# A change to a kernel

A Trainium2 kernel in raw Bass. Each change is traced through the code before it is run; then its result is given, and at the end why.

## The inputs

From the reference program:

~~~python
D_MODEL = 1024
BATCH = 1
SEQ = 512
DEPTH = 1
CHUNK = 64
LEFT_CHUNKS = 8
BAND = LEFT_CHUNKS + 1
EPS = 1e-5
D_FF = 2816
SSD_HEADS = 16
SSD_HEAD_DIM = 64
SSD_INNER = SSD_HEADS * SSD_HEAD_DIM
SSD_GROUPS = 2
SSD_STATE = 128
CONV_WIDTH = 4
CONV_DIM = SSD_INNER + 2 * SSD_GROUPS * SSD_STATE
ATT_HEADS = 8
ATT_HEAD_DIM = 64
ATT_INNER = ATT_HEADS * ATT_HEAD_DIM
MAX_REL = 256
MIX_WIDTH = SSD_INNER + ATT_INNER
PROJ_DIM = SSD_INNER + CONV_DIM + SSD_HEADS + 3 * ATT_INNER
DEPTH_2 = 2
PLE_DIM = 256
N_A_LAYERS = DEPTH_2 // 2
N_B_LAYERS = DEPTH_2 - N_A_LAYERS
GDN_HEADS = 8
GDN_HEAD_DIM = 128
GDN_WIDTH = GDN_HEADS * GDN_HEAD_DIM
GDN_CHUNK = 64
SB_HEADS = 8
SB_HEAD_DIM = 128
SB_WIDTH = SB_HEADS * SB_HEAD_DIM
SB_BLOCK = 128
FFN_HIDDEN = -(-8 * D_MODEL // (3 * 256)) * 256
EPS_2 = 1e-6
_drawn_inputs = setup_inputs
def setup_inputs(seed=0):
    out = dict(first_inputs(seed))
    for name, value in second_inputs(seed + 1).items():
        if name != "x":
            out[name + "_2"] = value
    return out
def setup_inputs(seed=0):
    import zlib
    import numpy as np
    out = dict(_drawn_inputs(seed))
    spreads = {}
    factors = {'ffn1_norm': 3.893,
     'ssd_norm': 3.308,
     'rel_bias': 8.0,
     'ffn2_norm': 6.852,
     'ln_mix_2': 3.123,
     'ln_ffn_2': 3.433,
     'ln_ple_2': 8.0,
     'gdn_norm_2': 5.903,
     'kv_norm_2': 5.655,
     'k_norm_2': 8.0,
     'sb_q_norm_2': 8.0}
    for name, (base, spread) in spreads.items():
        noise = np.random.default_rng([zlib.crc32(name.encode()), seed]).standard_normal(out[name].shape)
        drawn = base * np.exp(spread * noise) if base else spread * noise
        out[name] = __import__('jax').numpy.asarray(drawn.astype(out[name].dtype))
    for name, factor in factors.items():
        out[name] = (out[name] * factor).astype(out[name].dtype)
    return out
~~~

## The kernel

This version passes the check below. Parts that the changes do not touch are left out, as marked.

~~~python
from contextlib import ExitStack, contextmanager
import numpy as np
import concourse.bass as bass
from concourse import mybir
F32, F32R = mybir.dt.float32, mybir.dt.float32r
ALU, ACT, AX = mybir.AluOpType, mybir.ActivationFunctionType, mybir.AxisListType
P = 128
T = 512
NB = T // P
# ... lines 10 to 16 stand in the diff
REL = 256
GDN_HEADS = 8
EPS_1, EPS_2 = 1e-5, 1e-6
UNIT = 8 * P
W_SLOTS, RAW_SLOTS = 4, 2
# ... lines 22 to 25 left out
    plan, at = {}, 0
# ... lines 27 to 34 left out
COL, N_COL = column_plan()
LEVELS = (1, 2, 4, 8, 16, 32, 64)
MASKS = ["ident", "ones", "upper", "strict", "neg_tri", "neg_ones"] + [f"merge{b}" for b in LEVELS]
def constant_tiles():
    s, r = np.meshgrid(np.arange(P), np.arange(P), indexing="ij")
    tiles = [s == r, s >= 0, r >= s, r > s, -(s >= r).astype(np.float32), -np.ones((P, P))]
# ... lines 41 to 43 left out
class Walk:
    def __init__(self):
        self.unit = 0
        self.bank = 0
# ... lines 48 to 50 left out
        self.tiles = 0
        self.sums = 0
        self.norms = 0
        self.mids = 0
        self.gated = 0
        self.hups = 0
# ... lines 57 to 62 stand in the diff
        self.unit += count
        self.bank += count
        self.group ^= 1
        return at
    def square_layer(self, units):
        at = (self.unit, self.bank, self.group, self.prev_bank, self.squares)
# ... lines 69 to 74 left out
def each(eng, count, body, first=0, begin=0):
    at, end = begin + first, begin + count
    for u in range(begin, at):
        body(0, u)
    laps = (end - at) // 4
    if laps >= 2:
        with eng.Fori(0, laps) as i:
            for j in range(at, at + 4):
                body(i, j)
        at += laps * 4
    for u in range(at, end):
        body(0, u)
def tile_at(t, u):
    if isinstance(u, int):
        return t[:, u, :]
    return t[:, bass.ds(u, 1), :].rearrange("p a t -> p (a t)")
def col_at(t, u, n=1):
    return t[:, u:u + n] if isinstance(u, int) else t[:, bass.ds(u, n)]
FFN_UNITS = sum(2 * n + 2 * (n // 2) for n in HALVES)
AT_MIXER1 = FFN_UNITS
AT_MIXER2 = 2 * FFN_UNITS + 33 + 12
GATE_UNIT, OUT_UNIT = 25, 33
# ... lines 97 to 102 stand in the diff
    def place_of(item):
        return GATE_UNIT + item[1] if item[0] == "gate" else OUT_UNIT + 4 * item[1] + item[2]
    mixer2 = [24] + list(range(24)) + [place_of(item) for pair in FILLS + (TAIL2,) for item in pair]
# ... lines 106 to 112 left out
    order = list(range(count))
# ... lines 114 to 119 left out
        self.eng, self.sem, self.n, self.turn = eng, sem, 0, 0
# ... lines 121 to 136 left out
def build(nc, units, x_t, p_t, vectors, constants, rel_table, out_t):
    base = (nc.sbuf_base + 31) // 32 * 32
    limit = nc.sbuf_usable_end
    KB = 1024
    def place(name, at, shape, dtype=F32):
        size = int(np.prod(shape[1:])) * 4
        assert base + at + size <= limit, (name, base + at + size, limit)
        return nc.alloc_sbuf_tensor_at(name, shape, dtype, offset=base + at)
    with ExitStack() as ctx:
        def sem(name):
            return ctx.enter_context(nc.semaphore(name))
        raw = place("raw", 0, [P, RAW_SLOTS, UNIT])
        w_hi = place("w_hi", 8 * KB, [P, W_SLOTS, UNIT], F32R)
        w_lo = place("w_lo", 24 * KB, [P, W_SLOTS, UNIT], F32R)
        h = place("h", 40 * KB, [P, DK, T])
        x_hi = place("x_hi", 56 * KB, [P, DK, T], F32R)
        x_lo = place("x_lo", 72 * KB, [P, DK, T], F32R)
        mid_hi = place("mid_hi", 88 * KB, [P, 12, T], F32R)
        mid_lo = place("mid_lo", 112 * KB, [P, 12, T], F32R)
        rstd = place("rstd", 136 * KB, [P, T])
        sum_sq = place("sum_sq", 138 * KB, [P, T])
        sq = place("sq", 140 * KB, [P, 2, T])
        vec = place("vec", 144 * KB, [P, N_COL])
        assert N_COL <= 320
        const = place("const", 144 * KB + 1280, [P, len(MASKS), P])
        sel = place("sel", 144 * KB + 1280 + len(MASKS) * P * 4, [P, 40], F32R)
        XG, MID_HI, MID_LO = 56 * KB, 88 * KB, 112 * KB
        M = 152 * KB
        mask = {name: const[:, i, :] for i, name in enumerate(MASKS)}
# ... lines 166 to 172 stand in the diff
        r_fin = place("r_fin", MID_HI + 46 * KB, [P, T])
        qk = place("qk", M, [P, 8, T])
        v_tok = place("v_tok", M + 16 * KB, [P, NB, T])
        toep = place("toep", M + 24 * KB, [P, ATT_HEADS, T])
        bc = place("bc", M + 40 * KB, [P, 4, T])
        cs_row = place("cs_row", M + 48 * KB, [SSD_HEADS, T])
# ... lines 179 to 233 left out
        ps = ctx.enter_context(nc.psum_tensor("ps", [P, 8, T], F32))
# ... lines 235 to 237 left out
        s_w = [sem(f"unit_loaded_{i}") for i in range(RAW_SLOTS)]
        s_whi = sem("w_hi_ready")
        s_wlo = sem("w_lo_ready")
        s_used = sem("units_used")
        s_bank = sem("square_result_ready")
        s_free = sem("banks_free")
# ... lines 244 to 246 left out
        s_xlo = sem("x_lo_ready")
# ... lines 248 to 250 left out
        s_act1 = sem("gate_activated")
        s_prod = sem("gated_ready")
        s_mhi = sem("mid_hi_ready")
        s_mlo = sem("mid_lo_ready")
        s_dve = sem("vector_steps")
        s_act = sem("scalar_steps")
        s_hup = sem("h_updated")
        s_p = sem("p_loaded")
# ... lines 259 to 273 stand in the diff
            if w.norms == 0:
                pe.wait_ge(s_const2, 16)
            pe.wait_ge(s_sum, 8 * (w.norms + 1))
            nc.tensor.matmul(ps[:, bank, :], ones, sum_sq[:, :], start=True, stop=True).then_inc(s_msum, 1)
        def pe_column_layer(pe, w, count, after_first=None, x_hi=x_hi, x_lo=x_lo, sum_after=0):
            n0, b0, g = w.column_layer(count)
            def body(i, j):
                u, slot = i * 4 + j, (n0 + j) % W_SLOTS
                pe.wait_ge(s_wlo, n0 + u + 1)
                pe.wait_ge(s_free, b0 + u + 1)
                for k in range(DK):
                    if j == 0:
                        pe.wait_ge(s_xlo, w.tiles - DK + k + 1)
                    hi, lo = w_hi[:, slot, k * P:(k + 1) * P], w_lo[:, slot, k * P:(k + 1) * P]
                    out = ps[:, 4 * g + j % 4, :]
                    nc.tensor.matmul(out, hi, x_hi[:, k, :], start=(k == 0), stop=False)
                    nc.tensor.matmul(out, hi, x_lo[:, k, :], start=False, stop=False)
                    last = nc.tensor.matmul(out, lo, x_hi[:, k, :], start=False, stop=(k == DK - 1))
                last.then_inc(s_used, 1)
                if j == sum_after and after_first is not None:
                    after_first(4 * (g ^ 1))
            each(pe, count, body, first=sum_after + 1)
        def pe_square_half(pe, w, tiles, rhs, ready):
            n0, b0, g, prev, _ = w.square_layer(tiles // 2)
            for kp in range(tiles // 2):
                slot = (n0 + kp) % W_SLOTS
                pe.wait_ge(s_wlo, n0 + kp + 1)
                if kp == 0:
                    pe.wait_ge(s_free, prev + 4)
                for k2 in range(2):
                    k = 2 * kp + k2
                    ready(k)
                    r_hi, r_lo = rhs(k)
                    for m in range(4):
                        at = k2 * T + m * P
                        hi, lo = w_hi[:, slot, at:at + P], w_lo[:, slot, at:at + P]
                        out = ps[:, 4 * g + m, :]
                        nc.tensor.matmul(out, hi, r_hi, start=(k == 0), stop=False)
                        nc.tensor.matmul(out, hi, r_lo, start=False, stop=False)
                        last = nc.tensor.matmul(out, lo, r_hi, start=False, stop=(k == tiles - 1))
                        if k == tiles - 1 and m < 3:
                            last.then_inc(s_bank, 1)
                last.then_inc(s_used, 1)
        def wait_square(eng, layer, units_, m):
# ... lines 318 to 320 left out
            else:
                eng.wait_ge(s_used, n0 + units_)
        def act_round(act, i, n):
# ... lines 324 to 330 stand in the diff
            c = COL[gain][0] if gain else None
# ... lines 332 to 338 stand in the diff
                if squares:
                    if w.sums >= 2:
# ... lines 341 to 343 left out
                if gain == "final_mix":
# ... lines 345 to 347 left out
                    nc.scalar.activation(sq2[:, m % 2, :], h[:, m, :], ACT.Square, scale=vec[:, f:f + 1]).then_inc(s_sq2, 1)
        def dve_prep(dve, w, tiles, gain, squares=True, x_hi=x_hi, x_lo=x_lo):
            for m in tiles:
                if gain:
                    c = COL[gain][0] + m
                    dve.wait_ge(s_xhi, w.tiles + 1)
                    nc.vector.scalar_tensor_tensor(out=x_lo[:, m, :], in0=h[:, m, :], scalar=vec[:, c:c + 1],
                                                   in1=x_hi[:, m, :].bitcast(F32), op0=ALU.mult, op1=ALU.subtract).then_inc(s_xlo, 1)
                    w.tiles += 1
                if squares:
# ... lines 358 to 360 left out
                    else:
                        dve.wait_ge(s_sum, w.sums)
                        nc.vector.tensor_tensor(sum_sq[:, :], sum_sq[:, :], sq[:, m % 2, :], ALU.add).then_inc(s_sum, 1)
                    w.sums += 1
                if gain == "final_mix":
# ... lines 366 to 368 left out
                    else:
                        dve.wait_ge(s_sum2, m)
                        nc.vector.tensor_tensor(sum2[:, :], sum2[:, :], sq2[:, m % 2, :], ALU.add).then_inc(s_sum2, 1)
        def act_rstd(act, w, bank, eps):
            act.wait_ge(s_msum, w.norms + 1)
            nc.scalar.activation(rstd[:, :], ps[:, bank, :], ACT.Ln, bias=eps, scale=1.0 / D).then_inc(s_lnv, 1)
# ... lines 375 to 457 stand in the diff
                wait_square(dve, layer, units_, m)
                t = 4 * side + m
                nc.vector.scalar_tensor_tensor(out=h[:, t, :], in0=ps[:, 4 * layer[2] + m, :], scalar=scale, in1=h[:, t, :],
                                               op0=ALU.mult, op1=ALU.add).then_inc(s_free, 1)
                if prep and m:
                    dve_prep(dve, w, [t - 1], gain)
            if prep:
                dve_prep(dve, w, [4 * side + 3], gain)
# ... lines 466 to 489 left out
        s_col = sem("columns_ready")
        s_totp = sem("totals_in_psum")
# ... lines 492 to 498 stand in the diff
        s_dmin = sem("diagonal_exponents_ready")
        s_m = sem("decayed_cb_ready")
# ... lines 501 to 516 left out
        PAIR = {p_: n_ for n_, p_ in enumerate(pairs())}
# ... lines 518 to 520 left out
        def score_bank(ib):
            bank, at = ((1, 3 * P), (2, 0), (1, 0), (0, 0))[ib]
# ... lines 523 to 525 left out
        def pe_mixer1(pe, w):
            w.tiles += DK
            n0, b0, g = w.column_layer(9)
# ... lines 529 to 562 left out
            def values(p):
# ... lines 564 to 568 left out
                for a in range(NB):
                    first = PAIR[a, a]
# ... lines 571 to 589 left out
            def x_turn(m):
# ... lines 591 to 595 left out
                for a in range(NB):
                    last = nc.tensor.transpose(ps[:, XTURN, a * P:(a + 1) * P], xs[:, m, a * P:(a + 1) * P], ident)
# ... lines 598 to 604 stand in the diff
                    pe.wait_ge(s_conv, 11)
                else:
                    pe.wait_ge(s_dec, x - 1)
                nc.tensor.matmul(ps[:, SPREAD[x % 2], :], sel[0:64 + SSD_HEADS, x:x + 1].to_broadcast([64 + SSD_HEADS, P]), cs_parts[:, :],
                                 start=True, stop=True).then_inc(s_csb, 1)
            def y_pair(m):
                bank = Y_BANK[m % 2]
                pe.wait_ge(s_m, 2 * m + 2)
                pe.wait_ge(s_xdt, m + 1)
                if m == 0:
                    pe.wait_ge(s_mlo, mids + 4)
# ... lines 616 to 619 left out
                for a in range(NB):
                    for j in range(2):
                        slot, rows = (2 * m + j) % 4, slice(64 * j, 64 * j + 64)
                        last = nc.tensor.matmul(ps[rows, bank, a * P:(a + 1) * P], xdt[:, slot, a, :], decay[:, slot, a, :],
                                                start=(a == 0), stop=(a == NB - 1), skip_group_check=True)
                    for j in range(2):
                        slot, rows = (2 * m + j) % 4, slice(64 * j, 64 * j + 64)
# ... lines 627 to 1083 left out
        N_QKV = 25
# ... lines 1085 to 1139 left out
        LEVEL, MOVED, SETUP, SPARE = (1, 2), (3, 0), (4, 5), (6, 7)
# ... lines 1141 to 1144 left out
        SUM_BANK = (4, 5, 6, 7)
# ... lines 1146 to 1166 left out
        def level_out(j, part, b, c=None, side=None):
# ... lines 1168 to 1424 left out
        def act_mixer2(act, w, gain):
            n0, b0, g = w.column_layer(N_QKV)
            act_ahead(act, n0, 0, 0)
            act.wait_ge(s_msum, w.norms + 1)
            nc.scalar.activation(r_fin[:, :], ps[:, 4, :], ACT.Ln, bias=EPS_1, scale=1.0 / D).then_inc(s_lnv, 1)
# ... lines 1430 to 1438 stand in the diff
                x = 2 * p + j
                act.wait_ge(s_gbc, x + 1)
# ... lines 1441 to 1447 left out
                nc.scalar.activation(wide(gw["eg"][j]), ps[:, SETUP[j], :], ACT.Exp).then_inc(s_gem, 1)
            def norms(b):
# ... lines 1450 to 1452 left out
                scale = (128.0, 128.0 * EPS_2) if b < 2 else (1.0, EPS_2)
                bank = SUM_BANK[2 * (b % 2)]
# ... lines 1455 to 1579 left out
            layers = [w.square_layer(2), w.square_layer(2)]
# ... lines 1581 to 1589 left out
            for side in range(2):
                act_round(act, 0, n_t + 2 + side + AHEAD)
                act_prep(act, w, range(4 * side, 4 * side + 4), gain, lambda m: act.wait_ge(s_free, layers[side][1] + m % 4 + 5))
        def dve_mixer2(dve, w, ch, gain):
            n0, b0, g = w.column_layer(N_QKV)
            ch.step(nc.vector.memset(g_row[:, :], 0.0))
            nc.vector.memset(g_parts[:, :].bitcast(F32), 0.0)
            dve.wait_ge(s_rfin, 1)
            dve.wait_ge(s_msum2, 1)
# ... lines 1599 to 1605 stand in the diff
            wc = COL["gdn_conv"][0]
            def conv_tile(c, u, begin=0, end=5):
                out, cv = ps[:, u % 4, :], cv2[:, c % 4, :]
                tap = lambda q: vec[:, wc + 4 * c + q:wc + 4 * c + q + 1]
                if begin == 0:
                    dve.wait_ge(s_used, n0 + u + 1)
# ... lines 1612 to 1637 left out
                nc.vector.tensor_tensor(wide(gw["at"][j]), ps[:, SETUP[j], :], wide(gw["dm"][j]), ALU.mult).then_inc(s_gin, 1)
# ... lines 1639 to 1820 left out
        def pool_mixer2(pool, w, split_to):
# ... lines 1822 to 1837 left out
            for p in range(4):
                for n in range(6):
# ... lines 1840 to 1863 left out
                    if n == 5:
                        split_to(first + AHEAD + 3 * p + 2)
            split_to(first + AHEAD + 12)
            w.unit += 12
            w.square_layer(2)
            w.square_layer(2)
        s_gact = sem("embedding_gate_activated")
# ... lines 1871 to 1877 stand in the diff
            w.norms += 1
        def act_embed(act, w, gain):
            w.plo += 2
# ... lines 1881 to 1883 left out
            n0, b0, g = w.column_layer(8)
            act_ahead(act, n0, 0, 0)
            act_rstd(act, w, 4 * (g ^ 1), EPS_2)
            for u in range(8):
                if u:
                    act_ahead(act, n0, 0, u)
                act.wait_ge(s_free, b0 + u + 5)
                nc.scalar.activation(ff_gate[:, u % 2, :], ff_gate[:, u % 2, :], ACT.Sigmoid).then_inc(s_gact, 1)
                if gain is not None:
                    if u:
                        act_prep(act, w, [u - 1], gain, lambda m: act.wait_ge(s_hup, w.hups + m + 1), x_hi=mid_hi)
# ... lines 1895 to 1897 left out
        def dve_embed(dve, w, ch, gain):
# ... lines 1899 to 1904 left out
            n0, b0, g = w.column_layer(8)
# ... lines 1906 to 2323 left out
        def _(sp):
            def load(i, n, at=None):
                at = n if at is None else at
                unit = units[at] if isinstance(i, int) else units[bass.ds(i * 2 + at, 1), :, :].rearrange("a p n -> (a p) n")
                sp.dma_start(raw[:, n % 2, :], unit).then_inc(s_w[n % 2], 16)
            sp.dma_start(vec[:, :], vectors[:, :]).then_inc(s_const, 16)
            load(0, 0)
            for part in range(4):
                rows = slice(2 * part * P, 2 * (part + 1) * P)
                sp.dma_start(h[:, 2 * part:2 * part + 2, :], x_t[rows, :].rearrange("(k p) t -> p k t", p=P)).then_inc(s_x[part], 16)
                if part == 1:
                    load(0, 1)
            sp.wait_ge(s_wlo, 1)
# ... lines 2337 to 2357 stand in the diff
                sp.dma_start(out_t[rows, :].rearrange("(k p) t -> p k t", p=P), h[:, 2 * part:2 * part + 2, :]).then_inc(s_out, 16)
            sp.wait_ge(s_out, 64)
        @block.gpsimd
        def _(pool):
# ... lines 2362 to 2373 stand in the diff
                    w.column_layer(2 * tiles)
                    w.square_layer(tiles // 2)
# ... lines 2376 to 2380 left out
            ffn_walk()
            split_to(NREAL + AHEAD)
# ... lines 2383 to 2391 stand in the diff
            pe_mixer2(pe, w)
            pe_ffn(pe, w)
# ... lines 2394 to 2399 left out
        def _(act):
# ... lines 2401 to 2403 left out
            act_prep(act, w, range(4), "ffn1_norm", lambda m: act.wait_ge(s_x[m // 2], 16), squares=False)
            act_round(act, 0, 1)
# ... lines 2406 to 2442 stand in the diff
    from concourse import mybir as _mybir
    from concourse.bass_utils import run_bass_kernel_spmd as _run
# ... lines 2445 to 2453 left out
    def ffn_units(gate, up, down):
        parts, at = [], 0
        for tiles in HALVES:
            cols = slice(at * P, (at + tiles) * P)
# ... lines 2458 to 2481 left out
    vec = np.zeros((P, N_COL), np.float32)
    def put(name, block):
        at, n = COL[name]
# ... lines 2485 to 2512 left out
~~~

## The check

Each version is built for the chip and then run in the instruction-level simulator with its race detector on. The run must end, and the outputs must be finite and agree with the reference within bounds. A version can fail by a data race, a semaphore race, a deadlock, NaN or inf, wrong values, a read of memory that it has not written, or a refusal by the build. The simulator fills memory that was never written with NaN and refuses most reads of bytes that still belong to an earlier tile. The race detector takes semaphore waits and drains, with what follows from them, as order. Queue order serves between TensorE's matmuls and transposes, except in the row-tile case below; on another engine it does not order a compute instruction's write after an earlier compute instruction's read, whatever the distance. It also counts as data races, when nothing orders them, two engines on one PSUM bank and 32-partition quadrant, reads included; two matmuls from different row tiles of one tiling mode into one bank and quadrant; and two Pool instructions in which different Q7 cores both read or both write the same 16 partitions, the cores being counted from each operand's start partition. A wait on an engine's compute instruction covers its earlier compute instructions. Most reads of SBUF or PSUM bytes last written under another tensor's name are refused, padding included.

## Change 1, to the kernel above

~~~diff
--- before.py
+++ after.py
@@ -10,7 +10,9 @@
 D = 1024
 DK = D // P
 D_FF = 2816
-HALVES = (12, 10)
+HALVES = (6, 6, 6, 4)
+STRASSEN = (((4,), (0, 2, 4), (0, 2, 4), (0, 2)),) + (((2, 4), (0, 2, 4), (0, 2, 4), (0, 2)),) * 3
+HT = T // 2
 CONV = 4
 SSD_HEADS, SSD_DIM = 16, 64
 ATT_HEADS, ATT_DIM = 8, 64
@@ -57,6 +59,7 @@
         self.plo = 0
         self.batches = 0
         self.squared = 0
+        self.ffn = 0
     def column_layer(self, count):
         at = (self.unit, self.bank, self.group)
         self.prev_bank = self.bank
@@ -97,6 +100,17 @@
 FILLS = ((("gate", 0), ("gate", 1), ("gate", 2)), (("gate", 3), ("gate", 4), ("gate", 5)),
          (("out", 0, 0), ("out", 1, 0), ("gate", 6)), (("gate", 7), ("out", 0, 1), ("out", 1, 1)))
 AT_MIXER3 = AT_MIXER2 + 41 + FFN_UNITS + 10
+FFN_AT = (0, AT_MIXER1 + 45, AT_MIXER2 + 41, AT_MIXER3 + 32)
+def strassen_units():
+    gates = []
+    for start, layers in zip(FFN_AT, STRASSEN):
+        n = start
+        for tiles, picked in zip(HALVES, layers):
+            gates += [n + 2 * t for t in picked]
+            n += 3 * tiles
+    return gates
+S_GATES = strassen_units()
+S_OF = {n + side: x for x, n in enumerate(S_GATES) for side in range(2)}
 SB_FILLS = ((("v", 0), ("v", 1)), (("v", 2), ("v", 3)), (("out", 0, 0), ("out", 1, 0)), (("out", 0, 1), ("out", 1, 1)))
 TAIL2 = (("out", 0, 2), ("out", 1, 2), ("out", 0, 3), ("out", 1, 3))
 def unit_order(count):
@@ -166,7 +180,15 @@
         ident, ones = mask["ident"], mask["ones"]
         ff_gate = place("ff_gate", M, [P, 2, T])
         ff_up = place("ff_up", M + 4 * KB, [P, 2, T])
-        p_f = place("p_f", M + 8 * KB, [P, 2, T])
+        p_f = place("p_f", M + 48 * KB, [P, 2, T])
+        x_part = place("x_part", M, [P, 8, HT])
+        t_at = ((M + 8 * KB, M + 12 * KB), (MID_HI + 12 * KB, MID_LO + 12 * KB))
+        t_sum = [[place(f"t_sum{r}{i}", at, [P, 2, T]) for i, at in enumerate(t_at[r])] for r in range(2)]
+        t_lo = [[place(f"t_lo{r}{i}", at, [P, 2, T], F32R) for i, at in enumerate(t_at[r])] for r in range(2)]
+        t_hi = [place(f"t_hi{r}", M + (16 + 8 * r) * KB, [P, 4, T], F32R) for r in range(2)]
+        sx_sum = place("sx_sum", M + 32 * KB, [P, 4, 4, HT])
+        sx_lo = place("sx_lo", M + 32 * KB, [P, 4, 4, HT], F32R)
+        sx_hi = [place(f"sx_hi{i}", at + 16 * KB, [P, 2, 4, HT], F32R) for i, at in enumerate((MID_HI, MID_LO))]
         p_part = place("p_part", M + 16 * KB, [P, DK, T])
         sq2 = place("sq2", M + 16 * KB, [P, 2, T])
         sum2 = place("sum2", MID_HI + 44 * KB, [P, T])
@@ -259,15 +281,19 @@
         s_phi = sem("p_hi_ready")
         s_plo = sem("p_lo_ready")
         s_out = sem("out_written")
-        s_zero = sem("zeros_ready")
-        s_fold = sem("final_and_mix_gains_multiplied")
+        s_begun = sem("zeros_gains_and_selectors_ready")
         s_sq2 = sem("final_squares_ready")
         s_sum2 = sem("final_squares_summed")
         s_msum2 = sem("final_sum_over_features_ready")
-        s_rfin = sem("final_rstd_ready")
+        s_rfin = sem("final_rstd_and_mix_rstd_steps")
         s_var2 = sem("final_variance_ready")
-        s_ln2 = sem("final_log_variance_ready")
-        s_rmix = sem("mix_rstd_ready")
+        s_xpart = sem("x_parts_and_their_sums_hi_ready")
+        s_xsum = sem("x_sums_and_their_lo_ready")
+        s_tsum = sem("weight_sums_ready")
+        s_thi = sem("weight_sums_hi_ready")
+        s_tlo = sem("weight_sums_lo_ready")
+        s_prd = sem("strassen_products_ready")
+        s_sv = sem("strassen_steps")
         N_UNITS = units.shape[0]
         NREAL = N_UNITS - 4
         def pe_norm_sum(pe, w, bank):
@@ -324,7 +350,13 @@
             act.wait_ge(s_w[n % RAW_SLOTS], i * 32 + 16 * (n // RAW_SLOTS + 1))
             if n >= W_SLOTS:
                 act.wait_ge(s_used, i * 4 + (n + 1 - W_SLOTS))
-            nc.scalar.activation(w_hi[:, n % W_SLOTS, :], raw[:, n % RAW_SLOTS, :], ACT.Copy).then_inc(s_whi, 1)
+            begin = T if n - 1 in S_GATES else 0
+            nc.scalar.activation(w_hi[:, n % W_SLOTS, begin:], raw[:, n % RAW_SLOTS, begin:], ACT.Copy).then_inc(s_whi, 1)
+            if begin:
+                x = S_OF[n]
+                for part in range(2):
+                    act.wait_ge(s_tsum, 4 * x + 3 + part)
+                    nc.scalar.activation(t_hi[x % 2][:, 2 * part:2 * part + 2, :], t_sum[x % 2][part][:, :, :], ACT.Copy).then_inc(s_thi, 1)
         def act_ahead(act, n0, i, j):
             act_round(act, i, n0 + j + AHEAD)
         def act_prep(act, w, tiles, gain, ready, squares=True, x_hi=x_hi):
@@ -332,7 +364,7 @@
             for m in tiles:
                 ready(m)
                 if gain == "final_mix" and m == 0:
-                    act.wait_ge(s_fold, 1)
+                    act.wait_ge(s_begun, 2)
                 if gain:
                     nc.scalar.activation(x_hi[:, m, :], h[:, m, :], ACT.Copy, scale=vec[:, c + m:c + m + 1]).then_inc(s_xhi, 1)
                     w.tiles += 1
@@ -375,83 +407,257 @@
             act.wait_ge(s_lnv, w.norms + 1)
             nc.scalar.activation(rstd[:, :], rstd[:, :], ACT.Exp, scale=-0.5).then_inc(s_rstd, 1)
             w.norms += 1
+        def pe_strassen(pe, x, n, need, lent, g):
+            a, b, c = ps[:, 4 * g, 0:HT], ps[:, 4 * g + 1, 0:HT], ps[:, 4 * (g ^ 1) + 3, 0:HT]
+            gate, up, r = n % W_SLOTS, (n + 1) % W_SLOTS, x % 2
+            def product(out, slot, at, moving, start, done):
+                for k in range(4):
+                    cols = slice((at + k) * P, (at + k + 1) * P)
+                    hi, lo = w_hi[:, slot, cols], w_lo[:, slot, cols]
+                    m_hi, m_lo = moving(k)
+                    nc.tensor.matmul(out, hi, m_hi, start=(start and k == 0), stop=False, skip_group_check=True)
+                    nc.tensor.matmul(out, hi, m_lo, start=False, stop=False, skip_group_check=True)
+                    last = nc.tensor.matmul(out, lo, m_hi, start=False, stop=(k == 3), skip_group_check=True)
+                last.then_inc(done, 1)
+            def sum_product(out, i, moving, start):
+                for k in range(4):
+                    cols = slice(k * P, (k + 1) * P)
+                    hi, lo = t_hi[r][:, i, cols], t_lo[r][i // 2][:, i % 2, cols]
+                    m_hi, m_lo = moving(k)
+                    nc.tensor.matmul(out, hi, m_hi, start=(start and k == 0), stop=False, skip_group_check=True)
+                    nc.tensor.matmul(out, hi, m_lo, start=False, stop=False, skip_group_check=True)
+                    last = nc.tensor.matmul(out, lo, m_hi, start=False, stop=(k == 3), skip_group_check=True)
+                last.then_inc(s_prd, 1)
+            def plain(k0, begin):
+                return lambda k: (x_hi[:, k0 + k, begin:begin + HT], x_lo[:, k0 + k, begin:begin + HT])
+            def summed(i):
+                return lambda k: (sx_hi[k // 2][:, k % 2, i, :], sx_lo[:, k, i, :])
+            pe.wait_ge(s_wlo, n + 1)
+            pe.wait_ge(s_free, need)
+            product(a, gate, 0, plain(0, 0), True, s_prd)
+            pe.wait_ge(s_tlo, 2 * x + 1)
+            pe.wait_ge(s_free, need + 1)
+            sum_product(b, 1, summed(1), True)
+            pe.wait_ge(s_free, lent)
+            sum_product(c, 0, summed(0), True)
+            pe.wait_ge(s_tlo, 2 * x + 2)
+            pe.wait_ge(s_sv, 7 * x + 2)
+            sum_product(b, 2, summed(2), False)
+            product(a, gate, 4, plain(4, 0), False, s_used)
+            pe.wait_ge(s_sv, 7 * x + 3)
+            sum_product(b, 3, plain(4, HT), False)
+            pe.wait_ge(s_wlo, n + 2)
+            pe.wait_ge(s_sv, 7 * x + 4)
+            product(c, up, 4, summed(3), False, s_used)
         def pe_ffn(pe, w, sum_after=0):
             for half, tiles in enumerate(HALVES):
                 if half == 0:
                     w.tiles += DK
-                    pe_column_layer(pe, w, 2 * tiles, lambda bank: pe_norm_sum(pe, w, bank), sum_after=sum_after)
-                    w.norms += 1
-                else:
-                    pe_column_layer(pe, w, 2 * tiles)
+                n0, b0, g = w.column_layer(2 * tiles)
+                picked = STRASSEN[w.ffn][half]
+                for t in range(tiles):
+                    if t in picked:
+                        x = S_OF[n0 + 2 * t]
+                        if half == 0:
+                            pe.wait_ge(s_xsum, 15 * w.ffn + 15)
+                        pe_strassen(pe, x, n0 + 2 * t, b0 + 2 * t + 1, b0 + max(2 * t + 2, 4), g)
+                        continue
+                    for u in (2 * t, 2 * t + 1):
+                        slot = (n0 + u) % W_SLOTS
+                        pe.wait_ge(s_wlo, n0 + u + 1)
+                        pe.wait_ge(s_free, b0 + u + 1)
+                        for k in range(DK):
+                            if half == 0 and u == 0:
+                                pe.wait_ge(s_xlo, w.tiles - DK + k + 1)
+                            hi, lo = w_hi[:, slot, k * P:(k + 1) * P], w_lo[:, slot, k * P:(k + 1) * P]
+                            out = ps[:, 4 * g + u % 4, :]
+                            nc.tensor.matmul(out, hi, x_hi[:, k, :], start=(k == 0), stop=False)
+                            nc.tensor.matmul(out, hi, x_lo[:, k, :], start=False, stop=False)
+                            last = nc.tensor.matmul(out, lo, x_hi[:, k, :], start=False, stop=(k == DK - 1))
+                        last.then_inc(s_used, 1)
+                        if half == 0 and u == sum_after:
+                            pe_norm_sum(pe, w, 4 * (g ^ 1))
+                            w.norms += 1
                 mids = w.mids
+                pe.wait_ge(s_free, b0 + 2 * picked[-1] + 6)
                 for side in range(2):
                     pe_square_half(pe, w, tiles, lambda k: (mid_hi[:, k, :], mid_lo[:, k, :]),
                                    lambda k: pe.wait_ge(s_mlo, mids + k + 1))
                 w.mids += tiles
-        def act_ffn(act, w, eps, gain, load_p=None, early=0):
+            w.ffn += 1
+        def act_x_parts(act, w, own):
+            c = COL[own][0]
+            for k in range(4):
+                nc.scalar.activation(x_part[:, 2 * k, :], h[:, k, 0:HT], ACT.Copy, scale=vec[:, c + k:c + k + 1]).then_inc(s_xpart, 1)
+                nc.scalar.activation(x_part[:, 2 * k + 1, :], h[:, 4 + k, HT:T], ACT.Copy, scale=vec[:, c + 4 + k:c + 5 + k]).then_inc(s_xpart, 1)
+        def act_x_sums(act, w):
+            for i in range(2):
+                act.wait_ge(s_xsum, 15 * w.ffn + 9 + 2 * i + 2)
+                nc.scalar.activation(sx_hi[i][:, :, :, :].rearrange("p a b t -> p (a b t)"),
+                                     sx_sum[:, 2 * i:2 * i + 2, :, :].rearrange("p a b t -> p (a b t)"), ACT.Copy).then_inc(s_xpart, 1)
+        def act_ffn(act, w, eps, own, gain, load_p=None, late=False):
+            act_x_parts(act, w, own)
             for half, tiles in enumerate(HALVES):
                 n0, b0, g = w.column_layer(2 * tiles)
-                ahead = early if half == 0 else 0
-                for u in range(ahead):
-                    act_ahead(act, n0, 0, u)
+                picked = STRASSEN[w.ffn][half]
+                ahead = 0
                 if half == 0:
-                    act_rstd(act, w, 4 * (g ^ 1), eps)
+                    ahead = 3
+                    act_ahead(act, n0, 0, 0)
+                    act_x_sums(act, w)
+                    act_ahead(act, n0, 0, 1)
+                    if late:
+                        act_ahead(act, n0, 0, 2)
+                        act_rstd(act, w, 4 * (g ^ 1), eps)
+                    else:
+                        act_rstd(act, w, 4 * (g ^ 1), eps)
+                        act_ahead(act, n0, 0, 2)
                     if load_p is not None:
                         act.dma_start(p_f[:, :, :], p_t[load_p].rearrange("(k p) t -> p k t", p=P)).then_inc(s_p, 16)
                 mids, gated = w.mids, w.gated
-                def body(i, j):
-                    if j >= ahead:
-                        act_ahead(act, n0, i, j)
-                    pair, done = j // 2 % 2, i * 2 + j // 2
-                    if j % 2 == 0:
-                        act.wait_ge(s_free, i * 4 + (b0 + j + 5))
-                        nc.scalar.activation(ff_gate[:, pair, :], ff_gate[:, pair, :], ACT.Silu).then_inc(s_act1, 1)
-                    else:
-                        act.wait_ge(s_prod, gated + done + 1)
-                        nc.scalar.activation(tile_at(mid_hi, done), ff_up[:, pair, :], ACT.Copy).then_inc(s_mhi, 1)
-                each(act, 2 * tiles, body, first=max(1, ahead))
-                if half == 1 and load_p is not None:
+                for t in range(tiles):
+                    pair = t % 2
+                    if 2 * t >= ahead:
+                        act_ahead(act, n0, 0, 2 * t)
+                    act.wait_ge(s_free, b0 + 2 * t + 5)
+                    nc.scalar.activation(ff_gate[:, pair, :], ff_gate[:, pair, :], ACT.Silu).then_inc(s_act1, 1)
+                    if 2 * t + 1 >= ahead:
+                        act_ahead(act, n0, 0, 2 * t + 1)
+                    act.wait_ge(s_prod, gated + t + 1)
+                    product = ps[:, 4 * (g ^ 1) + 3, :] if t in picked else ff_up[:, pair, :]
+                    nc.scalar.activation(mid_hi[:, t, :], product, ACT.Copy).then_inc(s_mhi, 1)
+                if half == 3 and load_p is not None:
                     act.wait_ge(s_p, 16 * (w.plo // 2 + 1))
                     for k in range(2):
-                        nc.scalar.activation(mid_hi[:, 10 + k, :], p_f[:, k, :], ACT.Copy).then_inc(s_phi, 1)
+                        nc.scalar.activation(mid_hi[:, 4 + k, :], p_f[:, k, :], ACT.Copy).then_inc(s_phi, 1)
                 w.mids += tiles
                 w.gated += tiles
                 for side in range(2):
                     layer = w.square_layer(tiles // 2)
                     for kp in range(tiles // 2):
                         act_ahead(act, layer[0], 0, kp)
-                    if half == 1:
+                    if half == 3:
                         act_prep(act, w, range(4 * side, 4 * side + 4), gain,
                                  lambda m: act.wait_ge(s_free, layer[1] + m % 4 + 5))
-        def dve_ffn(dve, w, scale, gain, split_p=False):
+            w.ffn += 1
+        def dve_weight_sums(dve, x):
+            n, r = S_GATES[x], x % 2
+            gate, up = raw[:, n % RAW_SLOTS, :], raw[:, (n + 1) % RAW_SLOTS, :]
+            t1, t2 = t_sum[r][0][:, 0, :], t_sum[r][0][:, 1, :]
+            t3, t4 = t_sum[r][1][:, 0, :], t_sum[r][1][:, 1, :]
+            for unit in (n, n + 1):
+                dve.wait_ge(s_w[unit % RAW_SLOTS], 16 * (unit // RAW_SLOTS + 1))
+            if x >= 2:
+                dve.wait_ge(s_used, S_GATES[x - 2] + 2)
+            nc.vector.tensor_tensor(t1, up[:, 0:T], gate[:, 0:T], ALU.subtract).then_inc(s_tsum, 1)
+            nc.vector.tensor_tensor(t3, up[:, 0:T], up[:, T:2 * T], ALU.subtract).then_inc(s_tsum, 1)
+            dve.wait_ge(s_tsum, 4 * x + 1)
+            nc.vector.tensor_tensor(t2, up[:, T:2 * T], t1, ALU.subtract).then_inc(s_tsum, 1)
+            dve.wait_ge(s_tsum, 4 * x + 3)
+            nc.vector.tensor_tensor(t4, gate[:, T:2 * T], t2, ALU.subtract).then_inc(s_tsum, 1)
+        def dve_x_sums(dve, w, own):
+            c, f = COL[own][0], w.ffn
+            for k in range(4):
+                dve.wait_ge(s_xpart, 10 * f + 2 * k + 2)
+                gain = vec[:, c + k:c + k + 1]
+                nc.vector.scalar_tensor_tensor(out=sx_sum[:, k, 0, :], in0=h[:, k, HT:T], scalar=gain, in1=x_part[:, 2 * k + 1, :],
+                                               op0=ALU.mult, op1=ALU.add).then_inc(s_xsum, 1)
+                nc.vector.scalar_tensor_tensor(out=sx_sum[:, k, 2, :], in0=h[:, k, HT:T], scalar=gain, in1=x_part[:, 2 * k, :],
+                                               op0=ALU.mult, op1=ALU.subtract).then_inc(s_xsum, 1)
+            dve.wait_ge(s_xsum, 15 * f + 8)
+            nc.vector.tensor_tensor(sx_sum[:, :, 1, :], sx_sum[:, :, 0, :], x_part[:, 0:8:2, :], ALU.subtract).then_inc(s_xsum, 1)
+            dve.wait_ge(s_xsum, 15 * f + 9)
+            for k in range(4):
+                nc.vector.scalar_tensor_tensor(out=sx_sum[:, k, 3, :], in0=h[:, 4 + k, 0:HT], scalar=vec[:, c + 4 + k:c + 5 + k],
+                                               in1=sx_sum[:, k, 1, :], op0=ALU.mult, op1=ALU.subtract).then_inc(s_xsum, 1)
+        def dve_x_sums_lo(dve, w):
+            for i in range(2):
+                dve.wait_ge(s_xpart, 10 * w.ffn + 8 + i + 1)
+                nc.vector.tensor_tensor(sx_lo[:, 2 * i:2 * i + 2, :, :].rearrange("p a b t -> p (a b t)"),
+                                        sx_sum[:, 2 * i:2 * i + 2, :, :].rearrange("p a b t -> p (a b t)"),
+                                        sx_hi[i][:, :, :, :].rearrange("p a b t -> p (a b t)").bitcast(F32), ALU.subtract).then_inc(s_xsum, 1)
+        def dve_ffn(dve, w, scale, own, gain, split_p=False):
+            dve_x_sums(dve, w, own)
             for half, tiles in enumerate(HALVES):
                 n0, b0, g = w.column_layer(2 * tiles)
+                picked = STRASSEN[w.ffn][half]
                 if half == 0:
                     dve.wait_ge(s_rstd, w.norms + 1)
                     w.norms += 1
                 mids, gated = w.mids, w.gated
-                def body(i, j):
-                    u, pair, done = i * 4 + j, j // 2 % 2, i * 2 + j // 2
+                def plain(t):
+                    pair, u = t % 2, 2 * t
                     dve.wait_ge(s_used, n0 + u + 1)
-                    if j % 2 == 0:
-                        nc.vector.tensor_tensor(ff_gate[:, pair, :], ps[:, 4 * g + j % 4, :], rstd[:, :], ALU.mult).then_inc(s_free, 1)
+                    nc.vector.tensor_tensor(ff_gate[:, pair, :], ps[:, 4 * g + u % 4, :], rstd[:, :], ALU.mult).then_inc(s_free, 1)
+                    if half == 0 and t == picked[0] - 2:
+                        dve_weight_sums(dve, S_OF[n0 + 2 * picked[0]])
+                    if half == 0 and t == 0:
+                        dve_x_sums_lo(dve, w)
+                    dve.wait_ge(s_used, n0 + u + 2)
+                    nc.vector.tensor_tensor(ff_up[:, pair, :], ps[:, 4 * g + u % 4 + 1, :], rstd[:, :], ALU.mult).then_inc(s_free, 1)
+                    dve.wait_ge(s_act1, gated + t + 1)
+                    dve.wait_ge(s_free, b0 + u + 6)
+                    nc.vector.tensor_tensor(ff_up[:, pair, :], ff_up[:, pair, :], ff_gate[:, pair, :], ALU.mult).then_inc(s_prod, 1)
+                def plain_lo(t):
+                    dve.wait_ge(s_mhi, mids + t + 1)
+                    nc.vector.tensor_tensor(mid_lo[:, t, :], ff_up[:, t % 2, :], mid_hi[:, t, :].bitcast(F32), ALU.subtract).then_inc(s_mlo, 1)
+                def strassen_first(t):
+                    x = S_OF[n0 + 2 * t]
+                    a, b = ps[:, 4 * g, 0:HT], ps[:, 4 * g + 1, 0:HT]
+                    p1, u2 = ff_gate[:, 0, 0:HT], ff_up[:, 0, 0:HT]
+                    dve.wait_ge(s_prd, 5 * x + 1)
+                    nc.vector.tensor_copy(p1, a).then_inc(s_sv, 1)
+                    dve.wait_ge(s_prd, 5 * x + 2)
+                    dve.wait_ge(s_sv, 7 * x + 1)
+                    nc.vector.tensor_tensor(u2, b, p1, ALU.add).then_inc(s_sv, 1)
+                def strassen_rest(t):
+                    n = n0 + 2 * t
+                    x = S_OF[n]
+                    b, c, d, e = ps[:, 4 * g + 1, 0:HT], ps[:, 4 * (g ^ 1) + 3, 0:HT], ps[:, 4 * (g ^ 1) + 3, HT:T], ps[:, 4 * g, HT:T]
+                    gate, up = ps[:, 4 * g, :], ps[:, 4 * (g ^ 1) + 3, :]
+                    p1, u2, u3 = ff_gate[:, 0, 0:HT], ff_up[:, 0, 0:HT], ff_up[:, 0, HT:T]
+                    dve.wait_ge(s_prd, 5 * x + 4)
+                    nc.vector.tensor_tensor(u3, b, p1, ALU.add).then_inc(s_sv, 1)
+                    dve.wait_ge(s_sv, 7 * x + 3)
+                    nc.vector.tensor_tensor(d, c, u3, ALU.add).then_inc(s_sv, 1)
+                    if t + 2 in picked:
+                        dve_weight_sums(dve, x + 1)
+                    dve.wait_ge(s_prd, 5 * x + 5)
+                    nc.vector.tensor_tensor(e, b, p1, ALU.add).then_inc(s_sv, 1)
+                    dve.wait_ge(s_sv, 7 * x + 5)
+                    nc.vector.tensor_tensor(ff_gate[:, 0, :], gate, rstd[:, :], ALU.mult).then_inc(s_free, 1)
+                    dve.wait_ge(s_used, n + 2)
+                    nc.vector.tensor_tensor(c, c, u2, ALU.add).then_inc(s_sv, 1)
+                    dve.wait_ge(s_sv, 7 * x + 6)
+                    nc.vector.tensor_tensor(up, up, rstd[:, :], ALU.mult).then_inc(s_sv, 1)
+                    dve.wait_ge(s_act1, gated + t + 1)
+                    dve.wait_ge(s_sv, 7 * x + 7)
+                    nc.vector.tensor_tensor(up, up, ff_gate[:, 0, :], ALU.mult).then_inc(s_prod, 1)
+                    dve.wait_ge(s_mhi, mids + t + 1)
+                    nc.vector.tensor_tensor(mid_lo[:, t, :], up, mid_hi[:, t, :].bitcast(F32), ALU.subtract).then_inc(s_mlo, 1)
+                    dve.wait_ge(s_mlo, mids + t + 1)
+                    dve.sem_inc(s_free, 1)
+                for t in range(tiles):
+                    if t in picked:
+                        strassen_first(t)
+                        if t and t - 1 not in picked:
+                            plain_lo(t - 1)
+                        strassen_rest(t)
                     else:
-                        nc.vector.tensor_tensor(ff_up[:, pair, :], ps[:, 4 * g + j % 4, :], rstd[:, :], ALU.mult).then_inc(s_free, 1)
-                        dve.wait_ge(s_act1, gated + done + 1)
-                        dve.wait_ge(s_free, b0 + u + 5)
-                        nc.vector.tensor_tensor(ff_up[:, pair, :], ff_up[:, pair, :], ff_gate[:, pair, :], ALU.mult).then_inc(s_prod, 1)
-                        dve.wait_ge(s_mhi, mids + done + 1)
-                        nc.vector.tensor_tensor(tile_at(mid_lo, done), ff_up[:, pair, :], tile_at(mid_hi, done).bitcast(F32),
-                                                ALU.subtract).then_inc(s_mlo, 1)
-                each(dve, 2 * tiles, body)
-                if half == 1 and split_p:
+                        plain(t)
+                        if t + 1 not in picked:
+                            plain_lo(t)
+                if half == 3 and split_p:
                     dve.wait_ge(s_phi, w.plo + 2)
                     for k in range(2):
-                        nc.vector.tensor_tensor(mid_lo[:, 10 + k, :], p_f[:, k, :], mid_hi[:, 10 + k, :].bitcast(F32), ALU.subtract).then_inc(s_plo, 1)
+                        nc.vector.tensor_tensor(mid_lo[:, 4 + k, :], p_f[:, k, :], mid_hi[:, 4 + k, :].bitcast(F32), ALU.subtract).then_inc(s_plo, 1)
                 w.mids += tiles
                 w.gated += tiles
                 for side in range(2):
-                    dve_add_to_h(dve, w, tiles // 2, side, scale, gain, half == 1)
+                    dve_add_to_h(dve, w, tiles // 2, side, scale, gain, half == 3)
+                    if side == 0 and half < 3:
+                        dve_weight_sums(dve, S_OF[n0 + 3 * tiles])
+            w.ffn += 1
         def dve_add_to_h(dve, w, units_, side, scale, gain, prep=True):
             layer = w.square_layer(units_)
             for m in range(4):
@@ -492,7 +698,6 @@
         s_tot = sem("totals_ready")
         s_bias = sem("decay_biases_ready")
         s_csb = sem("cumsum_broadcast")
-        s_sel = sem("row_selectors_ready")
         s_csp = sem("cumsum_parts_ready")
         s_gpt = sem("gdn_row_parts_ready")
         s_dec = sem("decay_ready")
@@ -598,7 +803,7 @@
                 last.then_inc(s_xtp, 1)
             def broadcast(x):
                 if x == 0:
-                    pe.wait_ge(s_sel, 1)
+                    pe.wait_ge(s_begun, 3)
                     pe.wait_ge(s_csp, 3)
                     pe.wait_ge(s_pt, 24)
                 elif x == 1:
@@ -1430,9 +1635,9 @@
             act.wait_ge(s_lnv, w.norms + 1)
             nc.scalar.activation(r_fin[:, :], r_fin[:, :], ACT.Exp, scale=-0.5).then_inc(s_rfin, 1)
             act.wait_ge(s_var2, 2)
-            nc.scalar.activation(rstd[:, :], rstd[:, :], ACT.Ln, bias=EPS_2, scale=1.0 / D).then_inc(s_ln2, 1)
-            act.wait_ge(s_ln2, 1)
-            nc.scalar.activation(rstd[:, :], rstd[:, :], ACT.Exp, scale=-0.5).then_inc(s_rmix, 1)
+            nc.scalar.activation(rstd[:, :], rstd[:, :], ACT.Ln, bias=EPS_2, scale=1.0 / D).then_inc(s_rfin, 1)
+            act.wait_ge(s_rfin, 2)
+            nc.scalar.activation(rstd[:, :], rstd[:, :], ACT.Exp, scale=-0.5).then_inc(s_rfin, 1)
             w.norms += 1
             ch = w.act_steps
             def decays(p, j):
@@ -1599,7 +1804,7 @@
             nc.vector.tensor_tensor(rstd[:, :], ps[:, 5, :], r_fin[:, :], ALU.mult).then_inc(s_var2, 1)
             dve.wait_ge(s_var2, 1)
             nc.vector.tensor_tensor(rstd[:, :], rstd[:, :], r_fin[:, :], ALU.mult).then_inc(s_var2, 1)
-            dve.wait_ge(s_rmix, 1)
+            dve.wait_ge(s_rfin, 3)
             nc.vector.tensor_tensor(rstd[:, :], rstd[:, :], r_fin[:, :], ALU.mult).then_inc(s_rstd, 1)
             w.norms += 1
             dve.wait_ge(s_rstd, w.norms)
@@ -1871,7 +2076,7 @@
         def pe_embed(pe, w):
             for side in range(2):
                 plo = w.plo
-                pe_square_half(pe, w, 2, lambda k: (mid_hi[:, 10 + k, :], mid_lo[:, 10 + k, :]), lambda k: pe.wait_ge(s_plo, plo + k + 1))
+                pe_square_half(pe, w, 2, lambda k: (mid_hi[:, 4 + k, :], mid_lo[:, 4 + k, :]), lambda k: pe.wait_ge(s_plo, plo + k + 1))
             w.plo += 2
             w.tiles += DK
             pe_column_layer(pe, w, 8, lambda bank: pe_norm_sum(pe, w, bank))
@@ -2337,21 +2542,11 @@
             load(0, 2)
             sp.dma_start(const[:, :, :], constants[:, :, :]).then_inc(s_const2, 16)
             order = unit_order(N_UNITS)
-            n = 3
-            while n < N_UNITS:
-                run = 1
-                while n + run < N_UNITS and order[n + run] == order[n] + run:
-                    run += 1
-                if run >= 8:
-                    with sp.Fori(0, run // 2) as i:
-                        for j in (n, n + 1):
-                            sp.wait_ge(s_wlo, i * 2 + (j - 1))
-                            load(i, j, order[j])
-                    n += run // 2 * 2
-                else:
-                    sp.wait_ge(s_wlo, n - 1)
-                    load(0, n, order[n])
-                    n += 1
+            for n in range(3, N_UNITS):
+                sp.wait_ge(s_wlo, n - 1)
+                if n - 2 in S_OF:
+                    sp.wait_ge(s_tsum, 4 * S_OF[n - 2] + 4)
+                load(0, n, order[n])
             for part in range(4):
                 sp.wait_ge(s_hup, 16 + 2 * (part + 1))
                 rows = slice(2 * part * P, 2 * (part + 1) * P)
@@ -2362,12 +2557,18 @@
             w = Walk()
             pool_at = [0]
             def split_to(end):
-                n0 = pool_at[0]
-                def body(i, j):
-                    n = n0 + j
-                    pool.wait_ge(s_whi, i * 4 + (n + 1))
-                    nc.gpsimd.tensor_tensor(w_lo[:, n % W_SLOTS, :], raw[:, n % RAW_SLOTS, :], w_hi[:, n % W_SLOTS, :].bitcast(F32), ALU.subtract).then_inc(s_wlo, 1)
-                each(pool, end - n0, body)
+                for n in range(pool_at[0], end):
+                    begin = T if n - 1 in S_GATES else 0
+                    pool.wait_ge(s_whi, n + 1)
+                    nc.gpsimd.tensor_tensor(w_lo[:, n % W_SLOTS, begin:], raw[:, n % RAW_SLOTS, begin:], w_hi[:, n % W_SLOTS, begin:].bitcast(F32),
+                                            ALU.subtract).then_inc(s_wlo, 1)
+                    if begin:
+                        x = S_OF[n]
+                        for part in range(2):
+                            pool.wait_ge(s_tsum, 4 * x + 4)
+                            pool.wait_ge(s_thi, 2 * x + part + 1)
+                            nc.gpsimd.tensor_tensor(t_lo[x % 2][part][:, :, :], t_sum[x % 2][part][:, :, :],
+                                                    t_hi[x % 2][:, 2 * part:2 * part + 2, :].bitcast(F32), ALU.subtract).then_inc(s_tlo, 1)
                 pool_at[0] = end
             def ffn_walk():
                 for tiles in HALVES:
@@ -2383,9 +2584,9 @@
         @block.tensor
         def _(pe):
             w = Walk()
-            pe.wait_ge(s_zero, 1)
+            pe.wait_ge(s_begun, 1)
             for _ in range(4):
-                nc.tensor.matmul(ps[:, 7, :], ff_up[:, 0, 0:P], ff_up[:, 0, :], start=True, stop=True)
+                nc.tensor.matmul(ps[:, 7, :], p_f[:, 0, 0:P], p_f[:, 0, :], start=True, stop=True)
             pe_ffn(pe, w, 2)
             pe_mixer1(pe, w)
             pe_ffn(pe, w)
@@ -2406,37 +2607,37 @@
             act_prep(act, w, range(4, 8), "ffn1_norm", lambda m: act.wait_ge(s_x[m // 2], 16), squares=False)
             act_round(act, 0, 2)
             act_prep(act, w, range(8), None, lambda m: None)
-            act_ffn(act, w, EPS_1, "mix_norm", early=2)
+            act_ffn(act, w, EPS_1, "ffn1_norm", "mix_norm", late=True)
             act_mixer1(act, w, "ffn2_norm")
-            act_ffn(act, w, EPS_1, "final_mix")
+            act_ffn(act, w, EPS_1, "ffn2_norm", "final_mix")
             act_mixer2(act, w, "ln_ffn0")
-            act_ffn(act, w, EPS_2, "ln_ple0", 0)
+            act_ffn(act, w, EPS_2, "ln_ffn0", "ln_ple0", 0)
             act_embed(act, w, "kv_norm")
             act_mixer3(act, w, "ln_ffn1")
-            act_ffn(act, w, EPS_2, "ln_ple1", 1)
+            act_ffn(act, w, EPS_2, "ln_ffn1", "ln_ple1", 1)
             act_embed(act, w, None)
         @block.vector
         def _(dve):
             w = Walk()
             ch = Chain(dve, s_dve)
-            nc.vector.memset(ff_up[:, 0, :], 0.0).then_inc(s_zero, 1)
+            nc.vector.memset(p_f[:, 0, :], 0.0).then_inc(s_begun, 1)
             for b in range(4):
                 nc.vector.memset(rcol[:, b:b + 1], 0.0).then_inc(s_free, 1)
             dve.wait_ge(s_const, 16)
             dve_prep(dve, w, range(8), "ffn1_norm", squares=False)
             dve_prep(dve, w, range(8), None)
             a_, b_, c_ = (COL[name][0] for name in ("final_norm", "ln_mix0", "final_mix"))
-            nc.vector.tensor_tensor(vec[:, c_:c_ + 8], vec[:, a_:a_ + 8], vec[:, b_:b_ + 8], ALU.mult).then_inc(s_fold, 1)
+            nc.vector.tensor_tensor(vec[:, c_:c_ + 8], vec[:, a_:a_ + 8], vec[:, b_:b_ + 8], ALU.mult).then_inc(s_begun, 1)
             dve.wait_ge(s_const2, 16)
-            nc.vector.tensor_tensor(sel[:, :], ident[:, 0:40], ident[:, 64:104], ALU.add).then_inc(s_sel, 1)
-            dve_ffn(dve, w, 0.5, "mix_norm")
+            nc.vector.tensor_tensor(sel[:, :], ident[:, 0:40], ident[:, 64:104], ALU.add).then_inc(s_begun, 1)
+            dve_ffn(dve, w, 0.5, "ffn1_norm", "mix_norm")
             dve_mixer1(dve, w, ch, "ffn2_norm")
-            dve_ffn(dve, w, 0.5, "final_mix")
+            dve_ffn(dve, w, 0.5, "ffn2_norm", "final_mix")
             dve_mixer2(dve, w, ch, "ln_ffn0")
-            dve_ffn(dve, w, 1.0, "ln_ple0", True)
+            dve_ffn(dve, w, 1.0, "ln_ffn0", "ln_ple0", True)
             dve_embed(dve, w, ch, "kv_norm")
             dve_mixer3(dve, w, ch, "ln_ffn1")
-            dve_ffn(dve, w, 1.0, "ln_ple1", True)
+            dve_ffn(dve, w, 1.0, "ln_ffn1", "ln_ple1", True)
             dve_embed(dve, w, ch, None)
 def kernel(**inputs):
     import concourse.bacc as _bacc
~~~

### Trace

1. Inventory, in diff order.
- HALVES becomes (6,6,6,4); STRASSEN, HT=256, `w.ffn`, FFN_AT, S_GATES and S_OF are new.
- `p_f` moves to M+48K. New places: x_part, t_sum/t_lo, t_hi, sx_sum/sx_lo, sx_hi.
- s_zero, s_fold and s_sel merge into s_begun; s_ln2 and s_rmix merge into s_rfin. Seven semaphores are added.
- act_round and split_to handle only columns T: of a Strassen "up" unit, plus t_hi/t_lo.
- pe_strassen, pe_ffn, act_ffn and dve_ffn are rewritten. The embedding input moves to mid 4+k. SP loads are unrolled with an s_tsum wait.

2. Unit positions. The old FFN had 36+30=66 units; the new one has 18+18+18+12=66, so AT_MIXER values stand. FFN starts are 0, 66+45=111, 177+41=218 and AT_MIXER3+32. The 32 for mixer 3 rests on lines left out. Inside an FFN the next half starts at n0+3*tiles, as `n += 3 * tiles` says.

3. Algebra. Let A11, A12 be gate k-halves, A21, A22 up k-halves, and B11..B22 be x.
- t1=A21-A11, t3=A21-A22, t2=A22-t1, t4=A12-t2.
- sx0=B12+B22, sx2=B12-B11, sx1=sx0-B11, sx3=B21-sx1.
- u3 = A11B11+t2·sx1+t3·sx2 = A11B12+(A11-A21+A22)B22.
- d = u3+t1·sx0 = A21B12+A22B22. e = u3+t4·B22 = A11B12+A12B22.
- c+A22·sx3+u2 = A21B11+A22B21. a = A11B11+A12B21.

All four quarters are right, and they land as bank 4g = gate and the lent bank = up.

4. Space. x_part is 8 KB on ff_gate/ff_up. t slots are M+8..16K and MID+12..16K. t_hi is M+16..32K, sx_sum M+32..48K, and p_f ends at M+52K=204K, under about 208K. sx_hi takes MID+16..24K, so sx_hi[1] is 128..136K, just below rstd. mid uses 6 tiles, 12K. Does sum2 (132K) or sq2 (M+16K) hit live operands? They are written in half 3's prep, after DVE or ScalarE has waited on square results, which TensorE issues after its last Strassen product; matmuls complete in order. Free by then.

5. Names. t_sum is written by DVE, read by ScalarE and Pool, then the same bytes are written as t_lo and read as t_lo; the next t_sum is written whole before reading. sx_sum/sx_lo behave the same way. Warmup reads p_f[:,0] after its memset via s_begun 1. Whether a mixer operand in M..M+52K is loaded early, during an FFN, stands in lines left out.

6. X sums. ScalarE gives 8+2=10 increments per FFN, DVE 8+1+4+2=15. ScalarE waits 15f+11 and 15f+13, which are sx3 for k=1 and k=3. DVE waits 10f+9 and 10f+10 before each lo half; TensorE waits 15f+15. ff_gate is overwritten after DVE has waited for xsum 15f+9, which covers its reads of x_part. Counts agree.

7. Weight sums. DVE waits for both raw loads and, for x>=2, `s_used, S_GATES[x - 2] + 2`, so t_lo and t_hi of that parity are finished. tsum 1=t1, 2=t3, 3=t2, 4=t4. ScalarE part 0 takes 4x+3, part 1 takes 4x+4; Pool waits 4x+4 and thi. Loads n+2 and n+3 wait 4x+4, so raw n and n+1 stay intact; that also orders the next increments of s_w after DVE's wait.

8. Do the sums deadlock? The early rounds imply AHEAD=3. FFN 0: sums for unit 8 at t=2 need load 9, thus split 7, thus round 7, run by ScalarE before silu 2. FFN 1: sums for n0+4 at t=0 come after rstd; `act_ahead(2)` is round n0+5, needs tsum, and runs after act_rstd when not late. In FFN 0, round 5 follows unit 4, not a Strassen gate, so the early call is harmless. Middle: strassen_rest(0) wants load n+5, needing split n+3; round n+3 needs s_used n, already reached. Half boundary: load n0'+1 needs split n0'-1, whose round runs in side 0. ScalarE's round n0'+1 in side 1 waits for sums made after side 0's add. No cycle.

9. strassen_first(t) precedes plain_lo(t-1). Can ScalarE be held from mid_hi(t-1)? s_prod(t-1) is already given, and TensorE needs round n+1, made at j=2t-2. It proceeds.

10. TensorE against DVE inside a tile. prd: a, b, c, b, b. DVE steps 1 and 2 read a and b; TensorE waits sv 7x+2 before b and a again. Step 3 reads b after prd 4, and TensorE waits sv 3 before the third b. Step 4 reads c and writes d in its bank; the last c product waits sv 4. Step 5 writes e in a's bank after prd 5, which follows a's second product. Banks never meet. `start` clears bits only at the first product of each bank, so later ones accumulate. Each DVE operation has one PSUM input; the skill's limit is one.

11. Free counts. a needs b0+2t+1, b needs b0+2t+2: the users two tiles back. The lent bank needs max(b0+4, b0+2t+2): the previous layer all freed, or tile t-2's sem_inc. Squares in group g^1 wait b0+2·picked+6, exactly that last sem_inc. Last half: tile 2 gives b0+10. The plain tile after it has u=2t+2 and waits b0+2t+3, tile t-1's gate bank. The sem_inc follows a wait for s_mlo, so its place in order holds.

12. DVE on itself. p1 is rewritten by the gate multiply after sv 5; c after sv>=5; up after 6, product after 7. Does u2 overwrite ff_up[0] before plain_lo(t-2) ends? plain(t-1) waits `s_free, b0 + u + 6`, a later DVE instruction, covering it. plain_lo(t-1) uses pair 1. plain(t) for t=1 of a new half follows square results that waited for s_mlo.

13. mid 4+k. Half 2's tiles 4 and 5 are read by squares before half 3's columns; ScalarE and DVE write p there after s_used of those columns. Embedding's act_prep into mid_hi tiles 4 and 5 waits s_hup, later than the p products on TensorE.

14. Merged semaphores. s_begun is only DVE: 1, 2, 3. s_rfin is only ScalarE: 1, 2, 3; the DVE waits 1 then 3. In ScalarE's mixer rounds, `n - 1 in S_GATES` never sees a Strassen unit.

15. Weighing. No fault was met. Residual risks are early users of the workspace in omitted lines, the 32-unit figure, and rounding from the added sums. The riskiest new access is DVE and TensorE sharing the lent bank, closed by `pe.wait_ge(s_sv, 7 * x + 4)` and the `s_free, b0 + 2 * picked[-1] + 6` wait. The forecast is a pass.

Verdict before the run: it passes the check (chance of passing: 82 in 100).

### Result

The version passed the check. It also gave the right result on a Trainium2 chip.

## Why change 1 passed

A near version failed with a data race:

~~~text
RaceCondition: Single-core race (core 0)
WRITE(t_lo10_73) without proper synchronization with prior op READ(t_sum10_69) which is DVE instruction #80, but this WRITE is only synchronized with DVE instructions through #79.
Prior Instruction I-20521 : DVE TensorTensor wait:S[weight_sums_ready]>=7 out=[dt.float32@t_sum11_70_set+512:[[1024, 128], [1, 512]]] in=[dt.float32@raw_49_set+512:[[2048, 128], [1, 512]], dt.float32@t_sum10_69_set+512:[[1024, 128], [1, 512]]] op=AluOpType.subtract  update:S[weight_sums_ready]++1
[cut]
~~~

From that version to this one:

~~~diff
--- before.py
+++ after.py
@@ -2566,4 +2566,5 @@
                         x = S_OF[n]
                         for part in range(2):
+                            pool.wait_ge(s_tsum, 4 * x + 4)
                             pool.wait_ge(s_thi, 2 * x + part + 1)
                             nc.gpsimd.tensor_tensor(t_lo[x % 2][part][:, :, :], t_sum[x % 2][part][:, :, :],
~~~

The tight spot is the byte range shared by `t_sum[r][0]` and `t_lo[r][0]`. It holds t1 and t2, and DVE itself reads t2 when it forms t4: `nc.vector.tensor_tensor(t4, gate[:, T:2 * T], t2, ALU.subtract)`, the fourth increment of `s_tsum` for that x. ScalarE's part 0 waits only `4 * x + 3 + part`, that is 4x+3, so by that wait alone `s_thi` at 2x+1 proves t1, t3 and t2 done but not t4. `pool.wait_ge(s_tsum, 4 * x + 4)` makes Pool's overwrite wait for that last read.

The near version lacks this line. Its message names DVE #80 waiting for `weight_sums_ready` at 7, which is 4·1+3, so x=1. The instruction reads `t_sum10_69_set+512` (t2) and writes t4 in `t_sum11_70_set+512`. The later `WRITE(t_lo10_73)` is ordered only through #79, the third sum, exactly what ScalarE's wait carries. Part 1 was already covered, since ScalarE waits 4x+4 there.

The rule comes from the stated check: order is semaphore waits and drains with what follows from them. The near version's behaviour on a chip was not run. This version gave the right result on one.

The trace in hindsight. Step 7 came nearest: it lists t1, t3, t2, t4 as counts 1 to 4 and records "Pool waits 4x+4 and thi". It never says why `s_thi` alone falls short at part 0. Step 5 lists the readers of `t_sum` as "ScalarE and Pool" and leaves out DVE's own reads of t1 and t2; that gap hid the risk. Step 15 picks the lent bank instead as the riskiest access.

On recount, one clause is false as worded: step 5 says the next t_sum "is written whole before reading", but DVE reads t1 for t2 and t2 for t4 before the four sums are all written. Each byte is still written before it is read, so its conclusion on names stands. Step 2's 32, step 5's mixer operands, step 8's AHEAD and step 13's embedding order rest on left-out lines. The pass settles them for the simulator's run, and rounding within the check's bounds.

To carry over. When a split writes its low part over its own source under a second name, list every reader of those bytes, including the engine that made them and still uses them for a later sum, and check that the overwriting engine's waits reach the last such read.
